# A change to a kernel

A Trainium2 kernel in Tile. Each change is traced through the code before it is run; then its result is given, and at the end why.

## The inputs

From the reference program:

~~~python
D_MODEL = 1024
BATCH = 1
SEQ = 256
DEPTH = 2
N_EVEN = (DEPTH + 1) // 2
N_ODD = DEPTH // 2
D_FF = 2816
RMS_EPS = 1e-6
ROPE_THETA = 10000.0
GLA_HEADS = 4
GLA_DK = 64
GLA_DV = 128
GLA_GATE_RANK = 16
GLA_GATE_TAU = 16.0
GLA_CHUNK = 64
POOL_WINDOWS = (2, 4, 8, 16)
POOL_GROUPS = 4
POOL_GROUP_DIM = 128
POOL_DIM = POOL_GROUPS * POOL_GROUP_DIM
ATT_HEADS = 8
ATT_KV_HEADS = 2
ATT_HEAD_DIM = 128
IDX_HEADS = 4
IDX_DIM = 64
TOPK_MAX = 256
Q_BLOCK = 128
EVEN_SIZES = (GLA_HEADS * GLA_DK, GLA_HEADS * GLA_DK, GLA_HEADS * GLA_DV, GLA_HEADS * GLA_DV, GLA_GATE_RANK, POOL_DIM)
EVEN_IN = sum(EVEN_SIZES)
EVEN_SPLITS = tuple(int(s) for s in np.cumsum(EVEN_SIZES)[:-1])
EVEN_MIX = GLA_HEADS * GLA_DV + POOL_DIM
ODD_SIZES = (ATT_HEADS * ATT_HEAD_DIM, ATT_KV_HEADS * ATT_HEAD_DIM, ATT_KV_HEADS * ATT_HEAD_DIM, IDX_HEADS * IDX_DIM, IDX_DIM, IDX_HEADS)
ODD_IN = sum(ODD_SIZES)
ODD_SPLITS = tuple(int(s) for s in np.cumsum(ODD_SIZES)[:-1])
DEPTH_2 = 1
def setup_inputs(seed=0):
    out = dict(first_inputs(seed))
    for name, value in second_inputs(seed + 1).items():
        if name != "x":
            out[name + "_2"] = value
    return out
def setup_inputs(seed=0):
    import zlib
    import numpy as np
    out = dict(_drawn_inputs(seed))
    spreads = {}
    factors = {'ffn2_norm': 3.265,
     'gla_out_norm': 3.535,
     'pool_scale': 2.679,
     'ffn1_norm_2': 6.562,
     'mix_norm_2': 8.0,
     'mla_q_lat_norm_2': 8.0,
     'mla_kv_lat_norm_2': 8.0,
     'mla_q_nope_gain_2': 8.0,
     'mla_q_rope_gain_2': 8.0,
     'mla_k_nope_gain_2': 8.0,
     'mla_k_rope_gain_2': 8.0,
     'fox_q_gain_2': 8.0,
     'fox_k_gain_2': 8.0,
     'b_gate_2': 37.188,
     'ffn2_norm_2': 7.416}
    for name, (base, spread) in spreads.items():
        noise = np.random.default_rng([zlib.crc32(name.encode()), seed]).standard_normal(out[name].shape)
        drawn = base * np.exp(spread * noise) if base else spread * noise
        out[name] = __import__('jax').numpy.asarray(drawn.astype(out[name].dtype))
    for name, factor in factors.items():
        out[name] = (out[name] * factor).astype(out[name].dtype)
    return out
~~~

## The kernel

This version passes the check below. Parts that the changes do not touch are left out, as marked.

~~~python
from contextlib import ExitStack
import numpy as np
import concourse.bass as bass
import concourse.tile as tile
from concourse import mybir
from concourse._compat import with_exitstack
F32 = mybir.dt.float32
F32R = mybir.dt.float32r
I32 = mybir.dt.int32
AF = mybir.ActivationFunctionType
ALU = mybir.AluOpType
AX = mybir.AxisListType
PSUM = bass.MemoryType.PSUM
P = 128
D = 1024
KD = 8
NT = 2
NFU = 22
PAIRS = (0, 1, 10)
HALF = 512
EPS = 1e-6
PIECE = 512
NEG = -1e30
TAKEN = -3e38
BEHIND = {("m2", "gate"): 1, ("m0", "o"): 3, ("m1", "o"): 2}
ALL_STAGES = ("f0", "m0", "f1", "f2", "m1", "f3", "f4", "m2", "f5")
GAIN_ROW = {s: i for i, s in enumerate(ALL_STAGES)}
FINAL_ROW = 9
LEVELS = (128, 64, 32, 16, 8, 4)
EV_U = 388
EV_COLS = 4 * EV_U
IDX_A = 324
MLA_A = 360
WINDOWS = (2, 4, 8, 16)
C_IDENT, C_TRI, C_CAUS, C_INV = 0, 128, 256, 512
C_COLS = 592
M_BAND, M_LEVEL, M_BASE = 0, 1536, 1920
M_COLS = 2048
E_POOLW, E_GB, E_PS = 0, 512, 514
R_ROWS = (192, 128, 32, 32, 8)
# ... lines 41 to 85 left out
def macaron_kernel(ctx, tc, stages, x, wstream, gains, consts, mconsts, pos, e_small, e_gw, e_on,
# ... lines 87 to 91 left out
    V = nc.vector
# ... lines 93 to 97 left out
    cst = ctx.enter_context(tc.tile_pool(name="cst", bufs=1))
    rawp = ctx.enter_context(tc.tile_pool(name="raw", bufs=3))
    wp = ctx.enter_context(tc.tile_pool(name="w", bufs=4))
    xtp = ctx.enter_context(tc.tile_pool(name="xt", bufs=2))
    gp = ctx.enter_context(tc.tile_pool(name="gain", bufs=1))
    tmp = ctx.enter_context(tc.tile_pool(name="tmp", bufs=2))
    psA = ctx.enter_context(tc.tile_pool(name="psA", bufs=4, space=PSUM))
    psG = ctx.enter_context(tc.tile_pool(name="psG", bufs=2, space=PSUM))
    psT = ctx.enter_context(tc.tile_pool(name="psT", bufs=2, space=PSUM))
    uid = [0]
    def T(pool, cols, tag, dt=F32, parts=P, bufs=None):
        uid[0] += 1
        shape = [parts] + (list(cols) if isinstance(cols, (list, tuple)) else [cols])
        kw = {} if bufs is None else {"bufs": bufs}
        return pool.tile(shape, dt, tag=tag, name=f"{tag}_{uid[0]}", **kw)
    def bank(pool):
        return T(pool, HALF, {id(psA): "acc", id(psG): "g", id(psT): "t"}[id(pool)])
# ... lines 115 to 131 left out
    def front():
        want = {mybir.EngineType.Activation, mybir.EngineType.DVE}
        found = []
        for i in reversed(nc.cur_bb.bb.instructions):
            if i.engine in want:
                want.discard(i.engine)
                found.append(i)
                if not want:
                    break
        return found
    def split_block(key, off, n, step, hi, lo, pool):
        src = wstream[off:off + P * n].rearrange("(p n) -> p n", p=P)
        for s in range(2):
            raw = T(pool, 1024, "raw", bufs=4) if pool else T(rawp, 1024, "raw")
            nc.sync.dma_start(raw[:, :step], src[:, s * step:(s + 1) * step])
            for c0 in range(0, step, PIECE):
                c1 = min(step, c0 + PIECE)
                sl = slice(s * step + c0, s * step + c1)
                last["hi"] = nc.scalar.copy(hi[:, sl], raw[:, c0:c1])
                last["lo"] = V.tensor_tensor(lo[:, sl], raw[:, c0:c1], hi[:, sl].bitcast(F32), op=ALU.subtract)
    def W3(key, k, n):
        hi, lo = W(key)
        return (hi[:, :k * n].rearrange("p (k n) -> p k n", n=n),
                lo[:, :k * n].rearrange("p (k n) -> p k n", n=n))
    def mm3(o_, ah, al, bh, bl, first, last):
        mm(o_, lhsT=ah, rhs=bh, start=first, stop=False)
        mm(o_, lhsT=ah, rhs=bl, start=False, stop=False)
        mm(o_, lhsT=al, rhs=bh, start=False, stop=last)
    def split_to(hi, lo, src):
        last["split"] = nc.scalar.copy(hi, src)
        V.tensor_tensor(lo, src, hi.bitcast(F32), op=ALU.subtract)
    last = {}
    def tsl(t):
        return slice(t * P, (t + 1) * P)
# ... lines 166 to 172 left out
    def load_gain(row, pool=None, tag="gain"):
        g = T(pool or gp, D, tag)
        nc.scalar.dma_start(g, gains[row].partition_broadcast(P))
        return g
    def rsqrt_of(ms, n, tag):
        rs = T(tmp, n, tag)
        nc.gpsimd.tensor_tensor(rs, ms, nhalf[:, :n], op=ALU.pow)
        return rs
    def inv_rms(t):
        ss = T(tmp, 2, "ss")
        for s in range(2):
            sq = T(tmp, HALF, "sq", bufs=1)
            act(sq, h[t][:, s * HALF:(s + 1) * HALF], AF.Square, scale=1.0 / 32.0,
                accum_out=ss[:, s:s + 1])
        ms = T(tmp, 1, "ms")
        V.scalar_tensor_tensor(ms, ss[:, 0:1], EPS, ss[:, 1:2], op0=ALU.add, op1=ALU.add)
        return rsqrt_of(ms, 1, "rs")
    def transpose_split(src, hi, lo, n):
        pt = bank(psT)
        for k in range(n):
            pe_t(pt[:, k * P:(k + 1) * P], src[:, k * P:(k + 1) * P], ident)
        split_to(hi, lo, pt[:, :n * P].rearrange("p (k n) -> p k n", n=P))
    def norm_to(t, gain, xt):
        rs = inv_rms(t)
        xns = []
        for s in range(2):
            sl = slice(s * HALF, (s + 1) * HALF)
            xns.append(T(tmp, HALF, "xn"))
            last["xn"] = V.scalar_tensor_tensor(xns[s], h[t][:, sl], rs, gain[:, sl], op0=ALU.mult, op1=ALU.mult)
        return Turns([lambda s=s: to_xt(xns[s], xt, t, s) for s in range(2)])
    def to_xt(xn, xt, t, s):
        transpose_split(xn, xt[0][:, 4 * s:4 * s + 4, tsl(t)], xt[1][:, 4 * s:4 * s + 4, tsl(t)], 4)
    def new_xt():
        both = T(xtp, [KD, 2, NT * P], "xt", F32R)
        return both[:, :, 0], both[:, :, 1], both.rearrange("p k a n -> p k (a n)")
    nexts, late, tail = {}, [], []
    class Turns:
        def __init__(self, parts):
            self.parts = list(parts)
        def one(self):
            if self.parts:
                self.parts.pop(0)()
        def __call__(self):
            while self.parts:
                self.one()
    def finish():
        if tail:
            tail.pop()()
    def finish_at(*at):
        turns = tail.pop() if tail else None
        return lambda k: turns.one() if turns and k in at else None
    def prepare(si):
        if si < len(stages):
            st = stages[si]
            nexts[si] = {"gain": load_gain(GAIN_ROW[st]), "xt": None}
    def xt_of(si):
        if nexts[si]["xt"] is None:
            nexts[si]["xt"] = new_xt()
        return nexts[si]["xt"]
    def after(si, t, acc, scale):
        nxt = si + 1
        final = nxt < len(stages) and nexts[nxt].get("final")
        if final:
            xg = []
            s1 = T(tmp, 2, "ss")
            s2 = T(tmp, 2, "ss2")
        if nxt == len(stages):
            q = 256
            for n in range(4):
                sl = slice(n * q, (n + 1) * q)
                V.scalar_tensor_tensor(h[t][:, sl], acc[n // 2][:, (n % 2) * q:(n % 2 + 1) * q], scale or 1.0, h[t][:, sl],
                                       op0=ALU.mult, op1=ALU.add)
                nc.sync.dma_start(out[tsl(t), sl], h[t][:, sl])
            return lambda: None
        for n in range(2):
            sl = slice(n * HALF, (n + 1) * HALF)
            if scale is None:
                V.tensor_tensor(h[t][:, sl], acc[n], h[t][:, sl], op=ALU.add)
            else:
                V.scalar_tensor_tensor(h[t][:, sl], acc[n], scale, h[t][:, sl], op0=ALU.mult, op1=ALU.add)
            if final:
                xn = T(tmp, HALF, "xn")
                V.tensor_tensor(xn, h[t][:, sl], final[:, sl], op=ALU.mult)
                for d, z in ((s1, h[t][:, sl]), (s2, xn)):
                    sq = T(tmp, HALF, "sq", bufs=1)
                    act(sq, z, AF.Square, scale=1.0 / 32.0, accum_out=d[:, n:n + 1])
                xg.append(xn)
        if final:
            ms = T(tmp, 2, "ms2")
            V.scalar_tensor_tensor(ms[:, 0:1], s1[:, 0:1], EPS, s1[:, 1:2], op0=ALU.add, op1=ALU.add)
            V.tensor_tensor(ms[:, 1:2], s2[:, 0:1], s2[:, 1:2], op=ALU.add)
            V.scalar_tensor_tensor(ms[:, 1:2], ms[:, 0:1], EPS, ms[:, 1:2], op0=ALU.mult, op1=ALU.add)
            rs = rsqrt_of(ms, 2, "rs2")
            for n in range(2):
                sl = slice(n * HALF, (n + 1) * HALF)
                V.scalar_tensor_tensor(xg[n], xg[n], rs[:, 1:2], nexts[nxt]["gain"][:, sl],
                                       op0=ALU.mult, op1=ALU.mult)
            def settle():
                act(h[t], h[t], AF.Copy, scale=rs[:, 0:1])
                nc.gpsimd.tensor_tensor(h[t], h[t], final, op=ALU.mult)
            late.append(settle)
            return Turns([lambda n=n: to_xt(xg[n], xt_of(nxt), t, n) for n in range(2)])
        elif nxt < len(stages):
            return norm_to(t, nexts[nxt]["gain"], xt_of(nxt))
        return lambda: None
    def proj(dst, key, n, xt, t, hook=None):
        for kh in range(2):
            wh, wl = W3(key + (kh,), 4, n)
            for k in range(4):
                kk = 4 * kh + k
                if hook:
                    hook(kk)
                mm3(dst, xt[0][:, kk, tsl(t)], xt[1][:, kk, tsl(t)], wh[:, k], wl[:, k], kk == 0, kk == 7)
    def out_proj(acc, xt, t, stage, js, first, last, hook=None):
        for j in js:
            wh, wl = W3((stage, "o", j), 2, D)
            for k in range(2):
                kk = 2 * j + k
                a, b = xt[0][:, kk, tsl(t)], xt[1][:, kk, tsl(t)]
                if hook:
                    hook(j, k)
                for n in range(2):
                    sl = slice(n * HALF, (n + 1) * HALF)
                    mm3(acc[n], a, b, wh[:, k, sl], wl[:, k, sl],
                        first and j == js[0] and k == 0, last and j == js[-1] and k == 1)
    def bc(ap, axis, shape):
        return ap.unsqueeze(axis).to_broadcast(shape)
    def start(pool):
        grow = T(pool, D, "grow", bufs=1)
        one = T(pool, P, "one", bufs=1)
        nc.gpsimd.memset(grow[:P - 1], 0.0)
        nc.vector.memset(one, 1.0)
        half = [slice(s * HALF, (s + 1) * HALF) for s in range(2)]
        nc.scalar.dma_start(grow[P - 1:P], gains[0:1])
        nc.scalar.dma_start(ident, consts[:, C_IDENT:C_IDENT + P])
# ... lines 308 to 315 left out
        def stir(n):
            for _ in range(n):
                keep(mm(spare, lhsT=idle[:, :P], rhs=idle, start=True, stop=True))
# ... lines 319 to 323 left out
        for kh in range(2):
            key = (stages[0], "gp", 0, kh)
            src = wstream[offs[key][0]:offs[key][0] + P * 2048].rearrange("(p n) -> p n", p=P)
            marks.append(front())
            wcache[key] = [T(wp, 2048, n, F32R) for n in ("hi", "lo")]
            for s in range(2):
                raw = T(pool, 1024, "raw", bufs=4) if kh else T(rawp, 1024, "raw")
                step = 1024 if kh else PIECE
                for c in range(0, 1024, step):
                    nc.sync.dma_start(raw[:, c:c + step], src[:, s * 1024 + c:s * 1024 + c + step])
                for c in range(2):
                    raws[kh, 2 * s + c] = raw[:, c * PIECE:(c + 1) * PIECE]
        def w_hi(kh, i):
            hi = wcache[stages[0], "gp", 0, kh][0]
            keep(nc.scalar.copy(hi[:, i * PIECE:(i + 1) * PIECE], raws[kh, i]))
        def w_lo(kh, i, eng=V):
            hi, lo = [z[:, i * PIECE:(i + 1) * PIECE] for z in wcache[stages[0], "gp", 0, kh]]
            keep(eng.tensor_tensor(lo, raws[kh, i], hi.bitcast(F32), op=ALU.subtract))
        def x_n(t, s):
            xn[t, s] = T(pool, HALF, "xns", bufs=4)
            keep(V.scalar_tensor_tensor(xn[t, s], h[t][:, half[s]], rs[t], gb[s], op0=ALU.mult, op1=ALU.mult))
        def x_tr(t, s):
            pt[t, s] = bank(psT)
            for k in range(4):
                keep(pe_t(pt[t, s][:, tsl(k)], xn[t, s][:, tsl(k)], ident))
        def x_part(t, s):
            to = [z[:, 4 * s:4 * s + 4, tsl(t)] for z in xt_of(0)[:2]]
            return to, pt[t, s].rearrange("p (k n) -> p k n", n=P)
        def x_hi(t, s):
            (hi, lo), src_ = x_part(t, s)
            keep(nc.scalar.copy(hi, src_))
        def x_lo(t, s):
            (hi, lo), src_ = x_part(t, s)
            keep(V.tensor_tensor(lo, src_, hi.bitcast(F32), op=ALU.subtract))
        def x_rs(t):
            ss = T(tmp, 2, "ss")
            keep(act(T(tmp, HALF, "sq", bufs=1), h[t][:, half[0]], AF.Square, scale=1.0 / 32.0,
                     accum_out=ss[:, 0:1]))
            keep(V.tensor_tensor_reduce(out=T(pool, HALF, "sqv"), in0=h[t][:, half[1]], in1=h[t][:, half[1]],
                                        scale=1.0 / D, scalar=0.0, op0=ALU.mult, op1=ALU.add,
                                        accum_out=ss[:, 1:2]))
            ms = T(tmp, 1, "ms")
            keep(V.scalar_tensor_tensor(ms, ss[:, 0:1], EPS, ss[:, 1:2], op0=ALU.add, op1=ALU.add))
            rs.append(rsqrt_of(ms, 1, "rs"))
# ... lines 368 to 378 left out
        x_tr(0, 1)
        w_lo(0, 1, nc.gpsimd)
        w_hi(0, 2)
        w_hi(0, 3)
        w_lo(0, 2)
        w_lo(0, 3, nc.gpsimd)
        x_tr(1, 0)
        x_hi(1, 0)
# ... lines 387 to 403 left out
    def ffn(si):
# ... lines 405 to 408 left out
        fp = ctx2.enter_context(tc.tile_pool(name=f"ffn{si}", bufs=2, reuse_waits="tile"))
# ... lines 410 to 412 left out
        def glu(ps_g, ps_u, n):
            th = T(fp, 256, "th")
            act(th[:, :n], ps_g, AF.Tanh, scale=0.5)
            sg = T(fp, 256, "sg")
            V.scalar_tensor_tensor(sg[:, :n], th[:, :n], 1.0, ps_g, op0=ALU.add, op1=ALU.mult)
            hu = T(fp, 256, "hu", bufs=3)
            V.scalar_tensor_tensor(hu[:, :n], sg[:, :n], 0.5, ps_u, op0=ALU.mult, op1=ALU.mult)
            return hu
        def hid(p):
            if p not in hh:
                hh[p] = [T(fp, [2, NT * P], f"hid{a}", F32R, bufs=3) for a in "hl"]
            return hh[p]
# ... lines 425 to 442 left out
        def g_tr(p, t):
            hu = pend.pop((p, t))
            pt = bank(psT)
            for m in range(2):
                pe_t(pt[:, tsl(m)], hu[:, tsl(m)], ident)
            hi, lo = hid(p)
            split_to(hi[:, :, tsl(t)], lo[:, :, tsl(t)], pt[:, :256].rearrange("p (m n) -> p m n", n=P))
# ... lines 450 to 465 left out
        def down(u, t, half=(0, 1)):
            if t not in acc:
                acc[t] = [bank(psA) for _ in range(2)]
            wh, wl = W3((st, "d", u // 2), 2, D)
            a, b = [z[:, u % 2, tsl(t)] for z in hh[u // 2]]
            for n in half:
                sl = slice(n * HALF, (n + 1) * HALF)
                mm3(acc[t][n], a, b, wh[:, u % 2, sl], wl[:, u % 2, sl], cnt[t, n] == 0, cnt[t, n] == NFU - 1)
                cnt[t, n] += 1
        if si == 0:
# ... lines 476 to 500 left out
            with ExitStack() as order:
                for m in front():
                    order.enter_context(tc.issue_after(m))
                prepare(1)
        else:
            seq = ((0, 0), (1, 0), (0, 1), (1, 1))
            for i, pt_ in enumerate(seq):
                g_as(*pt_, finish_at(2, 5) if i == 1 else lambda k: None)
                if i:
                    g_tr(*seq[i - 1])
# ... lines 511 to 531 left out
        down(a - 1, 0)
        g_as(c, 1, lambda k: g_tr(c, 0) if k == 2 else None, (0,))
        if si + 1 == len(stages):
            g_as(c, 1, parts=(1,))
            down(a, 0)
# ... lines 537 to 542 left out
                    down(u, 1, (n,))
            after(si, 1, acc[1], 0.5)
            return
        down(a, 0)
        down(b, 0)
        fin = after(si, 0, acc[0], 0.5)
        g_as(c, 1, parts=(1,))
        down(a - 2, 1)
        down(a - 1, 1)
        g_tr(c, 1)
        fin()
        down(a, 1)
        down(b, 1)
        tail.append(after(si, 1, acc[1], 0.5))
    def mixer_gla(si):
        st = stages[si]
        xt = xt_of(si)
        prepare(si + 1)
        sp = ctx2.enter_context(tc.tile_pool(name="gla", bufs=1, reuse_waits="tile"))
        mc = T(sp, M_COLS, "mc")
        nc.scalar.dma_start(mc, mconsts)
        es = T(sp, E_PS + 4, "es")
        nc.scalar.dma_start(es, e_small)
        gw = T(sp, 256, "gw", parts=16)
        nc.scalar.dma_start(gw, e_gw)
        on = T(sp, HALF, "on")
        nc.scalar.dma_start(on, e_on.partition_broadcast(P))
        pj = [T(sp, EV_COLS, f"pj{t}") for t in range(NT)]
        uu = [p[:, 16:16 + HALF] for p in pj]
        vv = [p[:, 528:528 + HALF] for p in pj]
        gg = [p[:, 1040:1040 + HALF] for p in pj]
        def unit(u, t, hook=None):
            ps = bank(psG)
            proj(ps[:, :EV_U], (st, "p", u), EV_U, xt, t, hook)
            dst = pj[t][:, u * EV_U:(u + 1) * EV_U]
            nc.scalar.copy(dst, ps[:, :EV_U])
        qk = [T(sp, HALF, f"qk{j}") for j in range(2)]
        def qk_unit(j):
            wh, wl = W3((st, "qk", j), 8, 256)
            ps = bank(psG)
            for m in range(2):
                for k in range(KD):
                    mm3(ps[:, m * 256:(m + 1) * 256], wh[:, k, tsl(m)], wl[:, k, tsl(m)],
                        xt[0][:, k], xt[1][:, k], k == 0, k == 7)
            act(qk[j], ps, AF.Copy, scale=(0.125, 1.0)[j])
        unit(0, 0, finish_at(6, 7))
        unit(0, 1)
        pt = bank(psT)
        for t in range(NT):
            pe_t(pt[:16, tsl(t)], pj[t][:, :16], ident)
        aT = T(sp, 256, "aT", parts=16)
        V.tensor_copy(aT, pt[:16, :256])
        zp = bank(psT)
        for m in range(2):
            mm(zp[:, m * 256:(m + 1) * 256], lhsT=gw[:, tsl(m)], rhs=aT, start=True, stop=True)
        az = T(sp, HALF, "az")
        mn = T(sp, HALF, "mn")
        for m in range(2):
            sl = slice(m * 256, (m + 1) * 256)
            gb = es[:, E_GB + m:E_GB + m + 1]
            act(az[:, sl], zp[:, sl], AF.Abs, bias=gb)
            V.tensor_scalar(mn[:, sl], zp[:, sl], gb, 0.0, op0=ALU.add, op1=ALU.min)
        act(az, az, AF.Exp, scale=-1.0)
        act(az, az, AF.Ln, bias=1.0)
        V.tensor_tensor(mn, mn, az, op=ALU.subtract)
        ones = T(sp, P, "ones")
        nc.gpsimd.memset(ones, 1.0)
        bb = T(sp, HALF, "bb")
        for c in range(4):
            V.tensor_tensor_scan(bb[:, tsl(c)], ones, mn[:, tsl(c)], 0.0, op0=ALU.mult, op1=ALU.add)
        unit(1, 0)
        qk_unit(0)
        qk_unit(1)
        S = T(sp, 2 * HALF, "S")
        nc.gpsimd.memset(S, 0.0)
        S8 = S.rearrange("p (e i) -> p e i", i=P)
        qb = []
        for i in range(3):
            qb.append(T(sp, HALF, f"qb{i + 1}"))
            nc.gpsimd.memset(qb[i], 0.0)
        def base_level():
            b4 = bb.rearrange("p (n c) -> p n c", c=2)
            d2 = T(sp, 256, "d2")
            V.tensor_tensor(d2, b4[:, :, 1], b4[:, :, 0], op=ALU.subtract)
            V.tensor_scalar(d2, d2, -960.0, None, op0=ALU.max)
            e2 = T(sp, HALF, "az")
            act(e2[:, :256], d2, AF.Exp, scale=1.0 / 16.0)
            act(e2[:, 256:], d2, AF.Exp, scale=-1.0 / 16.0)
            kd0 = T(sp, HALF, "kd", bufs=3)
            o2 = kd0.rearrange("p (n c) -> p n c", c=2)
            s2 = qk[1].rearrange("p (n c) -> p n c", c=2)
            nc.gpsimd.tensor_copy(o2[:, :, 0], s2[:, :, 0])
            V.tensor_tensor(o2[:, :, 1], s2[:, :, 1], e2[:, 256:], op=ALU.mult)
            qb0 = T(sp, 2 * HALF, "qb0")
            nc.gpsimd.memset(qb0, 0.0)
            for par in range(2):
                r = slice(par * 64, par * 64 + 64)
                dst = qb0.rearrange("p (c e n d) -> p c e n d", c=4, e=2, d=2)[r, :, par]
                src = qk[0].rearrange("p (c n d) -> p c n d", c=4, d=2)[r]
                nc.gpsimd.tensor_copy(dst[:, :, :, 0], src[:, :, :, 0])
                V.tensor_tensor(dst[:, :, :, 1], src[:, :, :, 1],
                                e2[:, :256].rearrange("p (c n) -> p c n", c=4)[r], op=ALU.mult)
            for t in range(NT):
                ps = bank(psA)
                for m in range(2):
                    c = m * NT + t
                    mm(ps[:, m * 256:(m + 1) * 256], lhsT=kd0[:, tsl(c)], rhs=qb0[:, c * 256:(c + 1) * 256],
                       start=True, stop=True)
                V.copy_predicated(S8[:, 4 * t:4 * t + 4], bc(mc[:, M_BASE:M_BASE + P].bitcast(I32), 1, [P, 4, P]),
                                  ps.rearrange("p (e i) -> p e i", i=P))
        levels = {}
        def prepare_level(li):
            L = LEVELS[li]
            hf = L // 2
            nb = HALF // L
            bl = bb.rearrange("p (n c s) -> p n c s", c=2, s=hf)
            ref = bl[:, :, 0, hf - 1:hf].to_broadcast([P, nb, hf])
            dd = T(sp, HALF, "dd", bufs=3)
            dv = dd.rearrange("p (n c s) -> p n c s", c=2, s=hf)
            nc.gpsimd.tensor_tensor(dv[:, :, 0], ref, bl[:, :, 0], op=ALU.subtract)
            nc.gpsimd.tensor_tensor(dv[:, :, 1], bl[:, :, 1], ref, op=ALU.subtract)
            act(dd, dd, AF.Exp, scale=1.0 / 16.0)
            kd = T(sp, HALF, "kd", bufs=3)
            nc.gpsimd.tensor_tensor(kd, qk[1], dd, op=ALU.mult)
            qd = qb[li % 3]
            n1 = P // L
            for par in range(2):
                r = slice(par * 64, par * 64 + 64)
                V.tensor_tensor(
                    qd.rearrange("p (c e n s) -> p c e n s", c=4, e=2, s=hf)[r, :, par],
                    qk[0].rearrange("p (c n d s) -> p c n d s", c=4, n=n1, d=2)[r, :, :, 1],
                    dd.rearrange("p (c n d s) -> p c n d s", c=4, n=n1, d=2)[r, :, :, 1], op=ALU.mult)
            levels[li] = (kd, qd, hf)
        def level(li):
            kd, qd, hf = levels.pop(li)
            ps = bank(psA)
            for t in range(NT):
                for m in range(2):
                    c = m * NT + t
                    mm(ps[:, (t * 2 + m) * P:(t * 2 + m + 1) * P], lhsT=kd[:, tsl(c)], rhs=qd[:, tsl(c)],
                       start=True, stop=True)
            msk = mc[:, M_LEVEL + 64 * li:M_LEVEL + 64 * (li + 1)].bitcast(I32)
            V.copy_predicated(
                S8.rearrange("p e (n c s) -> p e n c s", c=2, s=hf)[:, :, :, 1],
                bc(msk, 1, [P, 8, 64]).rearrange("p e (n s) -> p e n s", s=hf),
                ps.rearrange("p (e n s) -> p e n s", e=8, s=hf))
        mix = new_xt()
        pTs = [T(sp, HALF, "mn"), T(sp, HALF, "pT")]
        def pool_window(g2):
            ps = bank(psG)
            for gi in range(2):
                g = 2 * g2 + gi
                bands = [mc[:, M_BAND + (3 * g + i) * P:M_BAND + (3 * g + i + 1) * P] for i in range(3)]
                base = gi * 256
                mm(ps[:, base:base + P], lhsT=uu[0][:, tsl(g)], rhs=bands[0], start=True, stop=True)
                mm(ps[:, base + P:base + 256], lhsT=uu[1][:, tsl(g)], rhs=bands[1], start=True, stop=False)
                mm(ps[:, base + P:base + 256], lhsT=uu[0][:, tsl(g)], rhs=bands[2], start=False, stop=True)
            nc.scalar.copy(pTs[g2], ps)
        def pool_mix(g2):
            ps = bank(psG)
            for gi in range(2):
                g = 2 * g2 + gi
                mm(ps[:, gi * 256:(gi + 1) * 256], lhsT=es[:, E_POOLW + g * P:E_POOLW + (g + 1) * P],
                   rhs=pTs[g2][:, gi * 256:(gi + 1) * 256], start=True, stop=True)
            for gi in range(2):
                g = 2 * g2 + gi
                src = ps[:, gi * 256:(gi + 1) * 256]
                sc = es[:, E_PS + g:E_PS + g + 1]
                act(mix[0][:, 4 + g], src, AF.Copy, scale=sc)
                V.scalar_tensor_tensor(mix[1][:, 4 + g], src, sc, mix[0][:, 4 + g].bitcast(F32),
                                       op0=ALU.mult, op1=ALU.subtract)
        unit(1, 1)
        base_level()
        prepare_level(0)
        prepare_level(1)
        unit(2, 0)
        level(0)
        prepare_level(2)
        level(1)
        prepare_level(3)
        unit(2, 1)
        level(2)
        pool_window(0)
        prepare_level(4)
        level(3)
        unit(3, 0)
        prepare_level(5)
        level(4)
        pool_window(1)
        pool_mix(0)
        level(5)
        unit(3, 1)
        gn = []
        for t in range(NT):
            th = T(sp, HALF, "gth")
            act(th, gg[t], AF.Tanh, scale=0.5)
            V.scalar_tensor_tensor(th, th, 1.0, gg[t], op0=ALU.add, op1=ALU.mult)
            V.scalar_tensor_tensor(gg[t], th, 0.5, on, op0=ALU.mult, op1=ALU.mult)
            gn.append(gg[t])
        def gla_out(t):
            ps = bank(psG)
            for m in range(2):
                if t:
                    ml = slice(m * 256, (m + 1) * 256)
                    mm(ps[:, ml], lhsT=qe[:, tsl(m)], rhs=S1[:, ml], start=True, stop=False)
                for hd in (2 * m, 2 * m + 1):
                    mm(ps[:, tsl(hd)], lhsT=S8[:, 4 * t + hd], rhs=vv[t][:, tsl(hd)], start=t == 0,
                       stop=t == 0 or hd % 2 == 1)
            sq = T(sp, HALF, "gth")
            act(sq, ps, AF.Square, scale=P ** -0.5)
            ss = T(sp, 4, "gss", bufs=2)
            V.tensor_reduce(ss, sq.rearrange("p (e d) -> p e d", d=P), axis=AX.X, op=ALU.add)
            V.tensor_scalar(ss, ss, EPS, None, op0=ALU.add)
            rs = rsqrt_of(ss, 4, "grs")
            y = T(sp, HALF, "gy", bufs=2)
            for hd in range(4):
                V.scalar_tensor_tensor(y[:, tsl(hd)], ps[:, tsl(hd)], rs[:, hd:hd + 1], gn[t][:, tsl(hd)],
                                       op0=ALU.mult, op1=ALU.mult)
            return lambda: transpose_split(y, mix[0][:, 0:4, tsl(t)], mix[1][:, 0:4, tsl(t)], 4)
        pool_mix(1)
        fin0 = gla_out(0)
        b3 = bb.rearrange("p (m t i) -> p m t i", m=2, t=NT)
        q3 = qk[0].rearrange("p (m t i) -> p m t i", m=2, t=NT)
        k3 = qk[1].rearrange("p (m t i) -> p m t i", m=2, t=NT)
        kd1 = T(sp, 256, "kd1")
        kd1v = kd1.rearrange("p (m i) -> p m i", m=2)
        V.tensor_tensor(kd1v, b3[:, :, 0, P - 1:P].to_broadcast([P, 2, P]), b3[:, :, 0], op=ALU.subtract)
        act(kd1, kd1, AF.Exp, scale=1.0 / 16.0)
        V.tensor_tensor(kd1v, kd1v, k3[:, :, 0], op=ALU.mult)
        pt = bank(psT)
        for m in range(2):
            pe_t(pt[:, tsl(m)], kd1[:, tsl(m)], ident)
        kdT = T(sp, 256, "kdT")
        nc.scalar.copy(kdT, pt[:, :256])
        sps = bank(psT)
        S1 = T(sp, HALF, "S1")
        nc.gpsimd.memset(S1, 0.0)
        for m in range(2):
            ml = slice(m * 256, (m + 1) * 256)
            mm(sps[:, ml], lhsT=kdT[:, tsl(m)], rhs=vv[0][:, ml], start=True, stop=True)
        for par in range(2):
            r = slice(par * 64, par * 64 + 64)
            nc.scalar.copy(S1.rearrange("p (m e d) -> p m e d", m=2, e=2)[r, :, par],
                           sps.rearrange("p (m e d) -> p m e d", m=2, e=2)[r, :, par])
        qe = T(sp, 256, "qe")
        qev = qe.rearrange("p (m i) -> p m i", m=2)
        act(qev, b3[:, :, 1], AF.Exp, scale=1.0 / 16.0)
        V.tensor_tensor(qev, qev, q3[:, :, 1], op=ALU.mult)
        fin1 = gla_out(1)
        acc = [[bank(psA) for _ in range(2)] for _ in range(NT)]
        out_proj(acc[0], mix, 0, st, (2, 3), True, False)
        fin0()
        out_proj(acc[1], mix, 1, st, (2, 3), True, False)
        fin1()
        out_proj(acc[0], mix, 0, st, (0, 1), False, True)
        fin = after(si, 0, acc[0], None)
        out_proj(acc[1], mix, 1, st, (0, 1), False, True, lambda j, k: fin.one() if (j, k) == (1, 1) else None)
        fin()
        tail.append(after(si, 1, acc[1], None))
    rot = {}
    def rotary_tables():
        pi = T(cst, 4, "posi", I32)
        nc.scalar.dma_start(pi, pos)
        pf = T(cst, 4, "posf")
        V.tensor_copy(pf, pi)
        n = 2 * 64 + 2 * 16
        tabs = T(cst, [2, n], "tabs")
        magic = 12582912.0
        i2pi = 0.15915494309189535
        c1, c2, c3 = 6.28125, 0.0019350051879882812, 3.019916050561733e-07
        half_pi = 1.5707963267948966
        with tc.tile_pool(name="rot", bufs=1, reuse_waits="tile") as rp:
            ang = T(rp, n, "ang")
            for s in range(2):
                w, i0, base = ((64, 0, 0), (16, 64, 128))[s]
                for t in range(NT):
                    V.tensor_scalar(ang[:, base + t * w:base + (t + 1) * w], cc[:, C_INV + i0:C_INV + i0 + w],
                                    pf[:, 2 * s + t:2 * s + t + 1], None, op0=ALU.mult)
            for j in range(2):
                kk = T(rp, n, f"kk{j}")
                if j == 0:
                    V.tensor_scalar(kk, ang, i2pi, 0.25, op0=ALU.mult, op1=ALU.add)
                    V.tensor_scalar(kk, kk, magic, None, op0=ALU.add)
                else:
                    V.tensor_scalar(kk, ang, i2pi, magic, op0=ALU.mult, op1=ALU.add)
                V.tensor_scalar(kk, kk, magic, None, op0=ALU.subtract)
                rr = T(rp, n, f"rr{j}")
                V.scalar_tensor_tensor(rr, kk, -c1, ang, op0=ALU.mult, op1=ALU.add)
                V.scalar_tensor_tensor(rr, kk, -c2, rr, op0=ALU.mult, op1=ALU.add)
                V.scalar_tensor_tensor(rr, kk, -c3, rr, op0=ALU.mult, op1=ALU.add)
                if j == 0:
                    V.tensor_scalar(rr, rr, half_pi, None, op0=ALU.add)
                V.tensor_scalar(rr, rr, 3.1415925, -3.1415925, op0=ALU.min, op1=ALU.max)
                act(tabs[:, j], rr, AF.Sin)
        for t in range(NT):
            rot["att", t] = [tabs[:, j, t * 64:(t + 1) * 64] for j in range(2)]
            rot["idx", t] = [tabs[:, j, t * 64:(t + 1) * 64:2] for j in range(2)]
            rot["mla", t] = [tabs[:, j, 128 + t * 16:128 + (t + 1) * 16] for j in range(2)]
    def rope(pool, dst, src, heads, hw, tabs, tag, bufs=1, eng=None):
        eng = eng or V
        shape = [P, heads, 2, hw]
        n = heads * 2 * hw
        both = T(pool, 2 * n, tag, bufs=bufs)
        xcv, xsv = [both[:, j * n:(j + 1) * n].rearrange("p (e c f) -> p e c f", c=2, f=hw) for j in range(2)]
        for tab, z in zip(tabs, (xcv, xsv)):
            tb = tab.unsqueeze(1).unsqueeze(1) if len(tab.shape) == 2 else tab.unsqueeze(1)
            eng.tensor_tensor(z, src, tb.to_broadcast(shape), op=ALU.mult)
        eng.tensor_tensor(dst[:, :, 0], xcv[:, :, 0], xsv[:, :, 1], op=ALU.subtract)
        eng.tensor_tensor(dst[:, :, 1], xcv[:, :, 1], xsv[:, :, 0], op=ALU.add)
    def masked_softmax(pool, ps, mask, n, w, scale, ssum, bufs):
        sm = T(pool, HALF, "sm", bufs=bufs)
        mx = T(pool, 8, "mx", bufs=bufs)
        heads = [sm[:, i * w:(i + 1) * w] for i in range(n)]
        for i, z in enumerate(heads):
            V.tensor_tensor_reduce(out=z, in0=ps[:, i * w:(i + 1) * w], in1=mask, scale=1.0, scalar=TAKEN,
                                   op0=ALU.add, op1=ALU.max, accum_out=mx[:, i:i + 1])
        V.tensor_scalar(mx[:, 4:4 + n], mx[:, :n], -scale, None, op0=ALU.mult)
        for i, z in enumerate(heads):
            act(z, z, AF.Exp, scale=scale, bias=mx[:, 4 + i:5 + i], accum_out=ssum[:, i:i + 1])
        return sm, heads
    def mixer_dsa(si):
# ... lines 864 to 866 left out
        sp = ctx2.enter_context(tc.tile_pool(name="dsa", bufs=1, reuse_waits="tile"))
# ... lines 868 to 882 left out
            def fin():
                pt = bank(psT)
                for m in range(3):
                    pe_t(pt[:, tsl(m)], r[:, tsl(m)], ident)
                nc.scalar.copy(qiT[t], pt[:, :256])
                nc.scalar.copy(kiT[:, tsl(t)], pt[:, 256:384])
# ... lines 889 to 896 left out
            def fin():
                pt = bank(psT)
                for m in range(2):
                    pe_t(pt[:, tsl(m)], r[:, tsl(m)], ident)
                nc.scalar.copy(kT[:, :, tsl(t)], pt[:, :256].rearrange("p (g n) -> p g n", n=P))
            return fin
        def unit_q(u, t):
# ... lines 904 to 907 left out
            nc.scalar.copy(r, ps)
            rope(sp, rv, rv, 4, 64, rot["att", t], "rqp", eng=nc.gpsimd)
            def fin():
                pt = bank(psT)
                for m in range(4):
                    pe_t(pt[:, tsl(m)], r[:, tsl(m)], ident)
                nc.scalar.copy(qT[t][:, 4 * u:4 * u + 4], pt.rearrange("p (g n) -> p g n", n=P))
            return fin
        def select(t):
# ... lines 917 to 919 left out
            for m in range(2):
                for par in range(2):
                    r = slice(par * 64, par * 64 + 64)
                    mm(both[par][:, m * w:(m + 1) * w], lhsT=qiT[t][r, tsl(m)], rhs=kiT[r, :w], start=True, stop=True)
            for par in range(2):
                act(rl[:, par * HALF:par * HALF + 2 * w], both[par][:, :2 * w], AF.Relu)
            isc = [T(sp, 256, f"isc{t}{i}") for i in range(2)]
            cur = caus[t]
# ... lines 928 to 933 left out
            def rounds(lo, hi):
                for r in range(lo, hi):
                    m = m8[:, 8 * r:8 * r + 8]
                    V.max(out=m, in_=cur)
                    V.match_replace(out=cur, in_to_replace=m, in_values=cur, imm_value=TAKEN)
                if hi == 8:
                    V.tensor_scalar(bias[t], cur, -2e38, NEG, op0=ALU.is_gt, op1=ALU.mult)
                    V.tensor_tensor(bias[t], bias[t], caus[t], op=ALU.add)
# ... lines 942 to 944 left out
        def scores(t, g):
# ... lines 946 to 949 left out
            for b0 in range(0, 4, n):
                ps = bank(psG if t and g else psA)
                for i in range(n):
                    mm(ps[:, i * w:(i + 1) * w], lhsT=qT[t][:, 4 * g + b0 + i], rhs=kT[:, g, :w],
# ... lines 954 to 960 left out
        def values(t, g):
            pts = []
            for s in range(t + 1):
# ... lines 964 to 967 left out
                if s:
                    V.tensor_copy(pT, pt)
                else:
                    nc.scalar.copy(pT, pt)
                pts.append(pT)
# ... lines 973 to 977 left out
        fa0 = unit_a(0)
        fk0 = unit_kv(0, finish_at(5, 6))
        fa0()
        fa1 = unit_a(1)
# ... lines 982 to 1016 left out
    def mixer_mla(si):
# ... lines 1018 to 1020 left out
        sp = ctx2.enter_context(tc.tile_pool(name="mla", bufs=1, reuse_waits="tile"))
# ... lines 1022 to 1025 left out
        gcol = T(sp, 2, "gcol")
        nc.gpsimd.memset(gcol, 1.0)
        for j in range(2):
            V.tensor_tensor(gcol[0:64, j:j + 1], col[:, 2 * j:2 * j + 1], col[:, 2 * j + 1:2 * j + 2], op=ALU.mult)
        bg = T(sp, 16, "bg")
        nc.scalar.dma_start(bg, r_bg)
        V.tensor_scalar(bg, bg, 0.5, None, op0=ALU.mult)
        ones = T(sp, P, "ones")
        nc.gpsimd.memset(ones, 1.0)
        pa = [T(sp, MLA_A, f"pa{t}") for t in range(NT)]
        lf = T(sp, 32, "lf")
        def unit_a(t):
            ps = bank(psG)
            proj(ps[:, :MLA_A], (st, "a", 0), MLA_A, xt, t)
            nc.scalar.copy(pa[t], ps[:, :MLA_A])
            V.tensor_tensor(lf[:, 8 * t:8 * t + 8], ps[:, 352:360], row[:, 384:392], op=ALU.add)
        rowv = {"q": (0, 192), "kv": (192, 320), "kr": (320, 352)}
        lat, krot = {}, {}
        def latents(t):
            ss = T(sp, 3, "ss3", bufs=2)
            for i, (a, b) in enumerate(rowv.values()):
                sq = T(sp, 192, "sq3", bufs=1)
                act(sq[:, :b - a], pa[t][:, a:b], AF.Square, scale=(b - a) ** -0.5, accum_out=ss[:, i:i + 1])
            V.tensor_scalar(ss, ss, EPS, None, op0=ALU.add)
            rs = rsqrt_of(ss, 3, "rs3")
            for i, (a, b) in enumerate(rowv.values()):
                V.scalar_tensor_tensor(pa[t][:, a:b], pa[t][:, a:b], rs[:, i:i + 1], row[:, a:b],
                                       op0=ALU.mult, op1=ALU.mult)
# ... lines 1054 to 1057 left out
        def latents_t(t):
            pt = bank(psT)
            for i, (a, b) in enumerate(((0, P), (P, 192), (192, 320))):
                pe_t(pt[:b - a, tsl(i)], pa[t][:, a:b], ident)
            lh = T(sp, 3 * P, "lath", F32R)
            ll = T(sp, 3 * P, "latl", F32R)
            split_to(lh[:, :P], ll[:, :P], pt[:, :P])
            split_to(lh[:64, P:2 * P], ll[:64, P:2 * P], pt[:64, P:2 * P])
            split_to(lh[:, 2 * P:], ll[:, 2 * P:], pt[:, 2 * P:3 * P])
            lat[t] = (lh, ll)
        qT = {t: T(sp, [8, P], "qT", bufs=2) for t in range(NT)}
        kT = T(sp, [8, 256], "kT")
        vt = [T(sp, HALF, "vt", bufs=4) for _ in range(NT)]
        def to_channels(src, w, dst, scale):
            for g in range(2):
                pt = bank(psT)
                for e in range(4):
                    pe_t(pt[:w, tsl(e)], src[:, 4 * g + e, :w], ident)
                sv = pt[:w].rearrange("p (e n) -> p e n", n=P)
                if scale is None:
                    V.tensor_copy(dst[:w, 4 * g:4 * g + 4], sv)
                else:
                    act(dst[:w, 4 * g:4 * g + 4], sv, AF.Copy, scale=scale)
        qtabs = {}
        for t in range(NT):
# ... lines 1083 to 1088 left out
        def mla_q(t):
# ... lines 1090 to 1093 left out
            for c0, nh in ((0, 5), (5, 3)):
                ps = bank(psA)[:, :nh * 96]
                sl = slice(c0 * 96, (c0 + nh) * 96)
                mm3(ps, lh[:, :P], ll[:, :P], wh[:, 0, sl], wl[:, 0, sl], True, False)
                mm3(ps, lh[:64, P:2 * P], ll[:64, P:2 * P], wh[:64, 1, sl], wl[:64, 1, sl], False, True)
                sq = T(sp, HALF, "sqq", bufs=2)
                act(sq[:, :nh * 96], ps, AF.Square)
                sv = sq[:, :nh * 96].rearrange("p (e d) -> p e d", d=96)
                V.tensor_reduce(ss[:, c0:c0 + nh], sv[:, :, :64], axis=AX.X, op=ALU.add)
# ... lines 1103 to 1107 left out
            G = nc.gpsimd
# ... lines 1109 to 1113 left out
        def mla_kv(t):
# ... lines 1115 to 1118 left out
            for n in range(2):
                ps = bank(psA)
                sl = slice(n * HALF, (n + 1) * HALF)
                mm3(ps, lh[:, 2 * P:], ll[:, 2 * P:], wh[:, 0, sl], wl[:, 0, sl], True, True)
                pv = ps.rearrange("p (e d) -> p e d", d=P)
                sq = T(sp, HALF, "sqq", bufs=2)
                sv = sq[:, :256].rearrange("p (e d) -> p e d", d=64)
                act(sv, pv[:, :, :64], AF.Square, scale=0.125)
                V.tensor_reduce(ss[:, 4 * n:4 * n + 4], sv, axis=AX.X, op=ALU.add)
                nc.scalar.copy(vt[t].rearrange("p (e d) -> p e d", d=64)[:, 4 * n:4 * n + 4], pv[:, :, 64:])
                nc.scalar.copy(kf[:, 4 * n:4 * n + 4, :64], pv[:, :, :64])
            V.tensor_scalar(ss, ss, EPS, None, op0=ALU.add)
            rs = rsqrt_of(ss, 8, "rsk")
            nc.gpsimd.tensor_tensor(kf[:, :, :64], kf[:, :, :64], bc(rs, 2, [P, 8, 64]), op=ALU.mult)
            nc.gpsimd.tensor_copy(kf[:, :, 64:], bc(krot[t], 1, [P, 8, 32]))
            return lambda: to_channels(kf, 96, kT[:, :, tsl(t)], None)
        yT = new_xt()
# ... lines 1136 to 1170 left out
        def outputs(br, t):
            ops = opsd[br, t]
            rc = T(sp, 8, "rc", bufs=2)
            V.reciprocal(rc, sums[br, t])
            y = T(sp, HALF, "sqq", bufs=2)
            V.tensor_tensor(y.rearrange("p (e d) -> p e d", d=64), ops.rearrange("p (e d) -> p e d", d=64),
                            bc(rc, 2, [P, 8, 64]), op=ALU.mult)
            return lambda: transpose_split(y, yT[0][:, 4 * br:4 * br + 4, tsl(t)],
                                           yT[1][:, 4 * br:4 * br + 4, tsl(t)], 4)
# ... lines 1180 to 1198 left out
        def gate(m):
            wh, wl = W3((st, "gate", m), 8, 256)
            ps = bank(psG)
            for j in range(2):
                for k in range(KD):
                    mm3(ps[:, j * 256:(j + 1) * 256], wh[:, k, tsl(j)], wl[:, k, tsl(j)],
                        xt[0][:, k], xt[1][:, k], k == 0, k == 7)
            th = T(sp, HALF, f"tg{m}")
            for j in range(2):
                act(th[:, j * 256:(j + 1) * 256], ps[:, j * 256:(j + 1) * 256], AF.Tanh, scale=0.5,
                    bias=bg[:, 8 * j + m:8 * j + m + 1])
            ths.append(th)
# ... lines 1211 to 1317 left out
    for si, st in enumerate(stages):
        if stages[si:si + 2] == ("f3", "f4"):
            finp = span.enter_context(tc.tile_pool(name="fin", bufs=1, reuse_waits="tile"))
# ... lines 1321 to 1358 left out
    for li, L in enumerate(LEVELS):
# ... lines 1360 to 1365 left out
def ktiles(w, n):
    return w.reshape(n, P, w.shape[1]).transpose(1, 0, 2)
# ... lines 1368 to 1370 left out
    for li in range(2):
# ... lines 1372 to 1418 left out
        src = (brm, brf)[key[2]]
# ... lines 1420 to 1439 left out
def kernel(**inputs):
# ... lines 1441 to 1444 left out
    for name, v in arrange(inputs, ALL_STAGES).items():
        v = np.ascontiguousarray(v)
        arrays[f"in_{name}_dram"] = v
        args.append(nc.dram_tensor(f"in_{name}_dram", v.shape, mybir.dt.from_np(v.dtype), kind="ExternalInput").ap())
    args.append(nc.dram_tensor("out_0_dram", (NT * P, D), F32, kind="ExternalOutput").ap())
# ... lines 1450 to 1454 left out
~~~

## The check

Each version is built for the chip and then run in the instruction-level simulator with its race detector on. The run must end, and the outputs must be finite and agree with the reference within bounds. A version can fail by a data race, a semaphore race, a deadlock, NaN or inf, wrong values, a read of memory that it has not written, or a refusal by the build. The simulator fills memory that was never written with NaN and refuses most reads of bytes that still belong to an earlier tile. Tile gives a tile its slot at its first write; tiles of one tag take their slots in the order in which the code first writes them, while other ready work may be reordered; a deadlock over slots is found when the kernel is built.

## Change 1, to the kernel above

~~~diff
--- before.py
+++ after.py
@@ -585,7 +585,8 @@
                     mm3(ps[:, m * 256:(m + 1) * 256], wh[:, k, tsl(m)], wl[:, k, tsl(m)],
                         xt[0][:, k], xt[1][:, k], k == 0, k == 7)
             act(qk[j], ps, AF.Copy, scale=(0.125, 1.0)[j])
-        unit(0, 0, finish_at(6, 7))
+        unit(0, 0)
+        unit(1, 0, finish_at(3, 5))
         unit(0, 1)
         pt = bank(psT)
         for t in range(NT):
@@ -610,38 +611,60 @@
         bb = T(sp, HALF, "bb")
         for c in range(4):
             V.tensor_tensor_scan(bb[:, tsl(c)], ones, mn[:, tsl(c)], 0.0, op0=ALU.mult, op1=ALU.add)
-        unit(1, 0)
-        qk_unit(0)
-        qk_unit(1)
         S = T(sp, 2 * HALF, "S")
         nc.gpsimd.memset(S, 0.0)
         S8 = S.rearrange("p (e i) -> p e i", i=P)
-        qb = []
-        for i in range(3):
-            qb.append(T(sp, HALF, f"qb{i + 1}"))
-            nc.gpsimd.memset(qb[i], 0.0)
+        halves = (slice(0, 64), slice(64, P))
+        def cleared(tag, cols=HALF):
+            z = T(sp, cols, tag)
+            nc.gpsimd.memset(z, 0.0)
+            return z
+        qb = [cleared(f"qb{i}") for i in range(3)]
+        kz = [cleared(f"kz{i}") for i in range(2)]
+        qb0 = cleared("qbb", 2 * HALF)
+        dqs, dks = [], []
+        def prepare_decay(li):
+            hf = LEVELS[li] // 2
+            bl = bb.rearrange("p (n c s) -> p n c s", c=2, s=hf)
+            ref = bl[:, :, 0, hf - 1:hf].to_broadcast([P, HALF // (2 * hf), hf])
+            for z, a, b in ((dqs, bl[:, :, 1], ref), (dks, ref, bl[:, :, 0])):
+                d = T(sp, 256, "dq", bufs=3) if z is dqs else T(sp, 256, f"dk{li}")
+                V.tensor_tensor(d.rearrange("p (n s) -> p n s", s=hf), a, b, op=ALU.subtract)
+                act(d, d, AF.Exp, scale=1.0 / 16.0)
+                z.append(d)
+        b4 = bb.rearrange("p (n c) -> p n c", c=2)
+        d2 = T(sp, 256, "dq", bufs=3)
+        V.tensor_tensor(d2, b4[:, :, 1], b4[:, :, 0], op=ALU.subtract)
+        V.tensor_scalar(d2, d2, -960.0, None, op0=ALU.max)
+        e2 = T(sp, HALF, "az")
+        act(e2[:, :256], d2, AF.Exp, scale=1.0 / 16.0)
+        act(e2[:, 256:], d2, AF.Exp, scale=-1.0 / 16.0)
+        unit(1, 1)
+        qk_unit(0)
+        for par, r in enumerate(halves):
+            dst = qb0.rearrange("p (c e n d) -> p c e n d", c=4, e=2, d=2)[r, :, par]
+            src = qk[0].rearrange("p (c n d) -> p c n d", c=4, d=2)[r]
+            nc.gpsimd.tensor_copy(dst[:, :, :, 0], src[:, :, :, 0])
+            V.tensor_tensor(dst[:, :, :, 1], src[:, :, :, 1],
+                            e2[:, :256].rearrange("p (c n) -> p c n", c=4)[r], op=ALU.mult)
+        def prepare_queries(li):
+            hf, n1 = LEVELS[li] // 2, P // LEVELS[li]
+            for par, r in enumerate(halves):
+                V.tensor_tensor(
+                    qb[li % 3].rearrange("p (c e n s) -> p c e n s", c=4, e=2, s=hf)[r, :, par],
+                    qk[0].rearrange("p (c n d s) -> p c n d s", c=4, n=n1, d=2)[r, :, :, 1],
+                    dqs[li].rearrange("p (c n s) -> p c n s", c=4, n=n1)[r], op=ALU.mult)
+        for li in range(len(LEVELS)):
+            prepare_decay(li)
+            if li < 3:
+                prepare_queries(li)
+        qk_unit(1)
+        kd0 = T(sp, HALF, "kd0")
+        o2 = kd0.rearrange("p (n c) -> p n c", c=2)
+        s2 = qk[1].rearrange("p (n c) -> p n c", c=2)
+        nc.gpsimd.tensor_copy(o2[:, :, 0], s2[:, :, 0])
+        V.tensor_tensor(o2[:, :, 1], s2[:, :, 1], e2[:, 256:], op=ALU.mult)
         def base_level():
-            b4 = bb.rearrange("p (n c) -> p n c", c=2)
-            d2 = T(sp, 256, "d2")
-            V.tensor_tensor(d2, b4[:, :, 1], b4[:, :, 0], op=ALU.subtract)
-            V.tensor_scalar(d2, d2, -960.0, None, op0=ALU.max)
-            e2 = T(sp, HALF, "az")
-            act(e2[:, :256], d2, AF.Exp, scale=1.0 / 16.0)
-            act(e2[:, 256:], d2, AF.Exp, scale=-1.0 / 16.0)
-            kd0 = T(sp, HALF, "kd", bufs=3)
-            o2 = kd0.rearrange("p (n c) -> p n c", c=2)
-            s2 = qk[1].rearrange("p (n c) -> p n c", c=2)
-            nc.gpsimd.tensor_copy(o2[:, :, 0], s2[:, :, 0])
-            V.tensor_tensor(o2[:, :, 1], s2[:, :, 1], e2[:, 256:], op=ALU.mult)
-            qb0 = T(sp, 2 * HALF, "qb0")
-            nc.gpsimd.memset(qb0, 0.0)
-            for par in range(2):
-                r = slice(par * 64, par * 64 + 64)
-                dst = qb0.rearrange("p (c e n d) -> p c e n d", c=4, e=2, d=2)[r, :, par]
-                src = qk[0].rearrange("p (c n d) -> p c n d", c=4, d=2)[r]
-                nc.gpsimd.tensor_copy(dst[:, :, :, 0], src[:, :, :, 0])
-                V.tensor_tensor(dst[:, :, :, 1], src[:, :, :, 1],
-                                e2[:, :256].rearrange("p (c n) -> p c n", c=4)[r], op=ALU.mult)
             for t in range(NT):
                 ps = bank(psA)
                 for m in range(2):
@@ -652,27 +675,11 @@
                                   ps.rearrange("p (e i) -> p e i", i=P))
         levels = {}
         def prepare_level(li):
-            L = LEVELS[li]
-            hf = L // 2
-            nb = HALF // L
-            bl = bb.rearrange("p (n c s) -> p n c s", c=2, s=hf)
-            ref = bl[:, :, 0, hf - 1:hf].to_broadcast([P, nb, hf])
-            dd = T(sp, HALF, "dd", bufs=3)
-            dv = dd.rearrange("p (n c s) -> p n c s", c=2, s=hf)
-            nc.gpsimd.tensor_tensor(dv[:, :, 0], ref, bl[:, :, 0], op=ALU.subtract)
-            nc.gpsimd.tensor_tensor(dv[:, :, 1], bl[:, :, 1], ref, op=ALU.subtract)
-            act(dd, dd, AF.Exp, scale=1.0 / 16.0)
-            kd = T(sp, HALF, "kd", bufs=3)
-            nc.gpsimd.tensor_tensor(kd, qk[1], dd, op=ALU.mult)
-            qd = qb[li % 3]
-            n1 = P // L
-            for par in range(2):
-                r = slice(par * 64, par * 64 + 64)
-                V.tensor_tensor(
-                    qd.rearrange("p (c e n s) -> p c e n s", c=4, e=2, s=hf)[r, :, par],
-                    qk[0].rearrange("p (c n d s) -> p c n d s", c=4, n=n1, d=2)[r, :, :, 1],
-                    dd.rearrange("p (c n d s) -> p c n d s", c=4, n=n1, d=2)[r, :, :, 1], op=ALU.mult)
-            levels[li] = (kd, qd, hf)
+            hf = LEVELS[li] // 2
+            kd = kz[li % 2]
+            k4 = [z.rearrange("p (n c s) -> p n c s", c=2, s=hf)[:, :, 0] for z in (kd, qk[1])]
+            V.tensor_tensor(k4[0], k4[1], dks[li].rearrange("p (n s) -> p n s", s=hf), op=ALU.mult)
+            levels[li] = (kd, qb[li % 3], hf)
         def level(li):
             kd, qd, hf = levels.pop(li)
             ps = bank(psA)
@@ -711,27 +718,30 @@
                 act(mix[0][:, 4 + g], src, AF.Copy, scale=sc)
                 V.scalar_tensor_tensor(mix[1][:, 4 + g], src, sc, mix[0][:, 4 + g].bitcast(F32),
                                        op0=ALU.mult, op1=ALU.subtract)
-        unit(1, 1)
+        prepare_level(0)
+        unit(2, 0)
         base_level()
-        prepare_level(0)
+        level(0)
+        prepare_queries(3)
         prepare_level(1)
-        unit(2, 0)
-        level(0)
         prepare_level(2)
+        pool_window(0)
+        unit(2, 1)
         level(1)
+        prepare_queries(4)
         prepare_level(3)
-        unit(2, 1)
         level(2)
-        pool_window(0)
+        prepare_queries(5)
         prepare_level(4)
+        pool_mix(0)
+        unit(3, 0)
         level(3)
-        unit(3, 0)
         prepare_level(5)
+        pool_window(1)
         level(4)
-        pool_window(1)
-        pool_mix(0)
         level(5)
         unit(3, 1)
+        pool_mix(1)
         gn = []
         for t in range(NT):
             th = T(sp, HALF, "gth")
@@ -759,12 +769,11 @@
                 V.scalar_tensor_tensor(y[:, tsl(hd)], ps[:, tsl(hd)], rs[:, hd:hd + 1], gn[t][:, tsl(hd)],
                                        op0=ALU.mult, op1=ALU.mult)
             return lambda: transpose_split(y, mix[0][:, 0:4, tsl(t)], mix[1][:, 0:4, tsl(t)], 4)
-        pool_mix(1)
         fin0 = gla_out(0)
         b3 = bb.rearrange("p (m t i) -> p m t i", m=2, t=NT)
         q3 = qk[0].rearrange("p (m t i) -> p m t i", m=2, t=NT)
         k3 = qk[1].rearrange("p (m t i) -> p m t i", m=2, t=NT)
-        kd1 = T(sp, 256, "kd1")
+        kd1 = T(sp, 256, "dk0")
         kd1v = kd1.rearrange("p (m i) -> p m i", m=2)
         V.tensor_tensor(kd1v, b3[:, :, 0, P - 1:P].to_broadcast([P, 2, P]), b3[:, :, 0], op=ALU.subtract)
         act(kd1, kd1, AF.Exp, scale=1.0 / 16.0)
@@ -772,7 +781,7 @@
         pt = bank(psT)
         for m in range(2):
             pe_t(pt[:, tsl(m)], kd1[:, tsl(m)], ident)
-        kdT = T(sp, 256, "kdT")
+        kdT = T(sp, 256, "dk2")
         nc.scalar.copy(kdT, pt[:, :256])
         sps = bank(psT)
         S1 = T(sp, HALF, "S1")
~~~

### Trace

1. The hunks, in diff order.
 - `unit(1, 0, finish_at(3, 5))` moves before `unit(0, 1)`, and the deferred tail now runs inside it (psG, psT, xt, wp tags).
 - `S`, `qb0..qb2`, `kz0`, `kz1` and `qbb` are cleared; `prepare_decay` adds tags `dq` (bufs=3) and `dk0..dk5`; `d2`, `e2`, the queries and `kd0` leave `base_level`.
 - `prepare_level` writes half of `kz[li % 2]` on VectorE.
 - The order of units, levels and pool steps changes.
 - `pool_mix(1)` moves ahead of the `gn` loop.
 - `kd1` takes tag `dk0`, `kdT` takes tag `dk2`.

2. Does a unit read xt columns of t=1 before the tail writes them? `to_xt` writes `tsl(t)`, and the tail is for t=1. `unit(0, 0)` and `unit(1, 0)` read `xt[0][:, kk, tsl(t)]` with t=0. `finish_at` pops the tail when its argument is evaluated, and the hook runs one part at kk=3 and one at kk=5. `norm_to` makes two parts, so both are written before `unit(0, 1)`, the first reader of t=1. The tile dependencies then carry the waits.

3. Weight slots. Keys are first used as p0 (two blocks), p1 (two blocks), qk0, qk1, p2, p3, the same first-use order as before. Four blocks span the second use of p0: p00, p01, p10, p11, and wp has four slots. The old code had the same span of four for p10, p11, qk0, qk1 up to `unit(1, 1)`. `unit(1, 1)` now precedes qk0. The body of `W` is left out, so its look-ahead cannot be read; no printed line shows a wait that closes on itself.

4. Space in pool `gla`, in fp32 columns. Removed: `d2` 256, `kd` 1536, `dd` 1536, `qb1..3` 1536, old `qb0` 1024, `kd1` 256, `kdT` 256, total 6400. Added: `qb0..2` 1536, `kz` 1024, `qbb` 1024, `dq` 768, `dk0..5` 1536, `kd0` 512, total 6400. The growth is zero.

5. The `dq` ring has three slots and seven tiles: `d2`, then `dqs[0..5]`. `d2` is last read by the two `act(e2...)` lines. `dqs[2]` takes its slot. `dqs[3]` takes that of `dqs[0]`, whose last reader is `prepare_queries(0)`, traced in trip li=0. `dqs[4]` follows `prepare_queries(1)`, `dqs[5]` follows `prepare_queries(2)`; both are inside the loop already. The last three tiles stay live for `prepare_queries(3..5)` with no eighth tile to demand a slot. So no slot waits on a later reader.

6. Shapes of the decay. For li=0, hf=64: `bl` is [P, 4, 2, 64], `ref` is broadcast to [P, 512/128=4, 64], and `d` is viewed [P, 4, 64]. For li=2, hf=16: 16 by 16. For li=5, hf=2: 128 by 2. Always 256 columns. In `prepare_queries`, `dqs[li]` as (c n s) with c=4, n=n1 gives s=64/n1, which is 64 at li=0 and 2 at li=5, equal to hf. Destination [r, :, par] is [64, 4, n1, hf]; all operands start at the same r, so inputs share a quadrant. Values are the old `dd` halves: `bl1 - ref` for queries and `ref - bl0` for keys, both exponents not above zero.

7. Are `qb` buffers overwritten early? `prepare_queries(3)` writes `qb[0]` after `level(0)`; (4) writes `qb[1]` after `level(1)`; (5) writes `qb[2]` after `level(2)`. Each write fills all 64 columns of its (c, par) part, so the cleared complement stays zero at every level.

8. `kz` has two buffers. `prepare_level(2)` follows `level(0)`, (3) follows `level(1)`, (4) follows `level(2)`, (5) follows `level(3)`. So every rewrite comes after the matmul that read the earlier contents, and Tile tracks that write-after-read.

9. Stale keys: at li=2, `kz[0]` still holds level-0 products in columns 16..31 and 48..63 of each 128-column group, since only `[:, :, 0]` at hf=16 is rewritten. Does that reach `S`? Those are key rows in a second half. The old `kd` also held nonzero products there, with a wrong decay for such pairs, and `V.copy_predicated` with `msk` had to drop them: query 65 with key 66 lies in the second half at level 0, no later level covers query 65 in its `[:, :, :, 1]` columns, yet a future key must stay zero. Hence the mask admits only first-half keys of the query's block, which are exactly the fresh rows. Stale values are finite, and the memset covers the rest, so no NaN enters PSUM.

10. Base level. `e2` reuses tag `az` (one slot); the last reader of the old tile is `V.tensor_tensor(mn, mn, az...)`, earlier. `qb0` names the 1024-column `qbb` tile by the time `base_level` runs, while tag `qb0` belongs to `qb[0]`; names and tags do not collide. `kd0` has both parities written, from `qk[1]`, after `qk_unit(1)`. `base_level` still precedes `level(0)`, so `S8` is layered in the old order.

11. Pool steps. `uu` covers columns 16..527; units 0 and 1 cover 0..775, and all four calls are done before `pool_window(0)`. `pTs[0]` uses tag `mn`, whose old tile was last read by the scans. `pool_mix(0)` follows `pool_window(0)`; `pool_mix(1)` follows `pool_window(1)`. `mix` first writes earlier, while the stage's `xt` is live, but xtp has two slots and the stage before has finished with its tile. `vv` needs units 1 and 2, `gg` units 2 and 3, all before `gla_out`.

12. Tags `dk0` and `dk2`, 256 columns each: their first tiles are last read in `prepare_level(0)` and `prepare_level(2)`, long before `kd1` and `kdT` are written. The reuse adds only a satisfied wait.

13. Engines: the decay arithmetic moved from GpSimd to VectorE, all in SBUF. The Trainium skill's PSUM page bars GpSimd from PSUM; the remaining GpSimd ops here are SBUF memsets and copies of `qk`, `kd0` and `qbb`, so none breaks that.

14. Weighing: no printed line yields a fault. The riskiest new access is the half-rewritten `kz` buffer, closed by the mask in `level`. The residual doubt is the unseen weight look-ahead in `W`. A pass is forecast.

Verdict before the run: it passes the check (chance of passing: 89 in 100).

### Result

The version passed the check. It also gave the right result on a Trainium2 chip.

## Why change 1 passed

A near version deadlocked:

~~~text
DeadlockException: Deadlock detected!
Tile qb0_424_2194 (needed by I-2195, InstMemset from kernel.py::620) is waiting for a slot of tag 'qb0' of pool 'gla' (bufs=1); all of that tag's slots are held by qb0_418_2182.
Tile gain_543_2933 (needed by I-2934, InstDMACopy from kernel.py::175) is waiting for a slot of tag 'gain' of pool 'gain' (bufs=1); all of that tag's slots are held by gain_380_1991.
Tile dk2_495_2686 (needed by I-2687, InstTensorCopy from kernel.py::784) is waiting for a slot of tag 'dk2' of pool 'gla' (bufs=1); all of that tag's slots are held by dk2_438_2315.
[cut]
~~~

From that version to this one:

~~~diff
--- before.py
+++ after.py
@@ -620,7 +620,7 @@
             nc.gpsimd.memset(z, 0.0)
             return z
-        qb = [cleared(f"qb{i}") for i in range(4)]
+        qb = [cleared(f"qb{i}") for i in range(3)]
         kz = [cleared(f"kz{i}") for i in range(2)]
-        qb0 = cleared("qb0", 2 * HALF)
+        qb0 = cleared("qbb", 2 * HALF)
         dqs, dks = [], []
         def prepare_decay(li):
@@ -652,10 +652,10 @@
             for par, r in enumerate(halves):
                 V.tensor_tensor(
-                    qb[li % 4].rearrange("p (c e n s) -> p c e n s", c=4, e=2, s=hf)[r, :, par],
+                    qb[li % 3].rearrange("p (c e n s) -> p c e n s", c=4, e=2, s=hf)[r, :, par],
                     qk[0].rearrange("p (c n d s) -> p c n d s", c=4, n=n1, d=2)[r, :, :, 1],
                     dqs[li].rearrange("p (c n s) -> p c n s", c=4, n=n1)[r], op=ALU.mult)
         for li in range(len(LEVELS)):
             prepare_decay(li)
-            if li < 4:
+            if li < 3:
                 prepare_queries(li)
         qk_unit(1)
@@ -680,5 +680,5 @@
             k4 = [z.rearrange("p (n c s) -> p n c s", c=2, s=hf)[:, :, 0] for z in (kd, qk[1])]
             V.tensor_tensor(k4[0], k4[1], dks[li].rearrange("p (n s) -> p n s", s=hf), op=ALU.mult)
-            levels[li] = (kd, qb[li % 4], hf)
+            levels[li] = (kd, qb[li % 3], hf)
         def level(li):
             kd, qd, hf = levels.pop(li)
@@ -723,5 +723,5 @@
         base_level()
         level(0)
-        prepare_queries(4)
+        prepare_queries(3)
         prepare_level(1)
         prepare_level(2)
@@ -729,7 +729,8 @@
         unit(2, 1)
         level(1)
-        prepare_queries(5)
+        prepare_queries(4)
         prepare_level(3)
         level(2)
+        prepare_queries(5)
         prepare_level(4)
         pool_mix(0)
~~~

The weakest place was the naming of the cleared tiles. `qb = [cleared(f"qb{i}") for i in range(3)]` uses tags `qb0` to `qb2`, and the variable `qb0` needs its own 1024-column tile. `qb0 = cleared("qbb", 2 * HALF)` gives it a separate tag.

In the near version it was `cleared("qb0", 2 * HALF)`, so two tiles shared a tag in a pool with `bufs=1`. The message names the pair: `qb0_424_2194`, needed by `InstMemset` I-2195, waits for the slot held by `qb0_418_2182`. The uids agree: 418 to 421 are `qb[0]` to `qb[3]`, 422 and 423 are `kz`, and 424 is the second `qb0`.

The first tile is not released while `level(0)`, `prepare_queries(4)` and `level(4)` still use it. `level(0)` first writes its `psA` tile after the two of `base_level`, which have the same tag and whose matmuls read the second tile, so the wait closes on itself. The `gain` and `dk2` waits are likely knock-on.

The rule comes from the message and the tag rule of the pools: a slot frees only after the last access to its tile. That build gave no program. The change from four query buffers to three is not shown to be needed (not run alone).

The trace in hindsight. Step 10 decided it: it saw that the variable `qb0` names the `qbb` tile while tag `qb0` belongs to `qb[0]`, though it gave this one clause and step 14 ranked `kz` as riskier. The sums recount: 6400 columns removed and added, seven `dq` tiles in three slots.

Steps 3 and 9 rest on unprinted code, the body of `W` and the mask constants in `mconsts`. The pass settles both doubts for the checker, and the chip run gave the right result.

To carry over. When a change clears extra buffers under generated tags such as `f"qb{i}"` in a one-slot pool, check that no other live tile has the same tag: if the first tile's last reader comes after the second tile's first write and depends on it, the build deadlocks.
